# A change to a kernel

A Trainium2 kernel in Tile for eight cores. Each change is traced through the code before it is run; then its result is given, and at the end why.

## The inputs

From the reference program:

~~~python
D_MODEL = 1024
BATCH = 1
SEQ = 128
DEPTH = 1
DEC_BATCH = 1
DEC_SEQ = 512
PAST_LEN = 128
GRID_W = 64
N_HEADS = 8
QK_DIM = 64
V_DIM = 2 * QK_DIM
QK_COLS = N_HEADS * 2 * QK_DIM
V_COLS = N_HEADS * V_DIM
AXIS_DIM = QK_DIM // 2
ROPE_BASE = 10000.0
CONV_W = D_MODEL
CONV_K = 3
N_GROUPS = 4
EXPERTS_PER_GROUP = 4
N_EXPERTS = N_GROUPS * EXPERTS_PER_GROUP
TOP_K = 2
D_EXPERT = 512
Q_BLOCK = 128
IN_COLS = 3 * CONV_W + 2 * QK_COLS + V_COLS + 2 * D_MODEL
EPS = 1e-6
kernel_name = "hybrid_diffusion_conv_diffattn_hmoe_step"
_drawn_inputs = setup_float32
def setup_float32(seed: int = 0) -> dict:
    key = jax.random.key(0)
    ks = jax.random.split(key, 32)
    f32 = jnp.float32
    def nrm(k, shape, scale=1.0):
        return jax.random.normal(k, shape, f32) * scale
    d = D_MODEL
    return {
        "x_prompt": nrm(ks[0], (BATCH, SEQ, d)),
        "x_sample": nrm(ks[1], (DEC_BATCH, DEC_SEQ, d)),
        "cache_k": nrm(ks[2], (DEC_BATCH, DEPTH, PAST_LEN, N_HEADS, 2, QK_DIM)),
        "cache_v": nrm(ks[3], (DEC_BATCH, DEPTH, PAST_LEN, N_HEADS, V_DIM)),
        "c": nrm(ks[4], (DEC_BATCH, d)),
        "c_ctx": nrm(ks[5], (d,)),
        "w_ada": nrm(ks[6], (DEPTH, d, 6 * d), d ** -0.5),
        "b_ada": nrm(ks[7], (DEPTH, 6 * d), 0.02),
        "norm1_g": 1.0 + nrm(ks[8], (DEPTH, d), 0.02),
        "w_in": nrm(ks[9], (DEPTH, d, IN_COLS), d ** -0.5),
        "conv_w": nrm(ks[10], (DEPTH, CONV_K, CONV_W), CONV_K ** -0.5),
        "w_conv_out": nrm(ks[11], (DEPTH, CONV_W, d), CONV_W ** -0.5),
        "q_norm_g": 1.0 + nrm(ks[12], (DEPTH, QK_DIM), 0.02),
        "k_norm_g": 1.0 + nrm(ks[13], (DEPTH, QK_DIM), 0.02),
        "lambda_q1": nrm(ks[14], (DEPTH, QK_DIM), 0.1),
        "lambda_k1": nrm(ks[15], (DEPTH, QK_DIM), 0.1),
        "lambda_q2": nrm(ks[16], (DEPTH, QK_DIM), 0.1),
        "lambda_k2": nrm(ks[17], (DEPTH, QK_DIM), 0.1),
        "subln_g": 1.0 + nrm(ks[18], (DEPTH, V_DIM), 0.02),
        "w_attn_out": nrm(ks[19], (DEPTH, V_COLS, d), V_COLS ** -0.5),
        "w_o": nrm(ks[20], (DEPTH, d, d), d ** -0.5),
        "norm2_g": 1.0 + nrm(ks[21], (DEPTH, d), 0.02),
        "w_grp": nrm(ks[22], (DEPTH, d, N_GROUPS), d ** -0.5),
        "b_grp": nrm(ks[23], (DEPTH, N_GROUPS), 0.01),
        "w_exp": nrm(ks[24], (DEPTH, d, N_EXPERTS), d ** -0.5),
        "b_exp": nrm(ks[25], (DEPTH, N_EXPERTS), 0.01),
        "w1": nrm(ks[26], (DEPTH, N_EXPERTS, d, D_EXPERT), d ** -0.5),
        "w3": nrm(ks[27], (DEPTH, N_EXPERTS, d, D_EXPERT), d ** -0.5),
        "w2": nrm(ks[28], (DEPTH, N_EXPERTS, D_EXPERT, d), D_EXPERT ** -0.5),
    }
def setup_float32(seed=0):
    import zlib
    import numpy as np
    out = dict(_drawn_inputs(seed))
    spreads = {}
    factors = {'q_norm_g': 6.288,
     'k_norm_g': 2.826,
     'lambda_q1': 8.0,
     'lambda_q2': 4.457,
     'lambda_k2': 3.253,
     'subln_g': 13.319,
     'b_grp': 15.51,
     'b_exp': 14.283,
     'cache_k': 8.0,
     'cache_v': 8.0,
     'norm2_g': 3.943}
    for name, (base, spread) in spreads.items():
        noise = np.random.default_rng([zlib.crc32(name.encode()), seed]).standard_normal(out[name].shape)
        drawn = base * np.exp(spread * noise) if base else spread * noise
        out[name] = __import__('jax').numpy.asarray(drawn.astype(out[name].dtype))
    for name, factor in factors.items():
        out[name] = (out[name] * factor).astype(out[name].dtype)
    return out
def setup_inputs():
    return {k: jnp.asarray(v).astype(jnp.bfloat16) for k, v in setup_float32(0).items()}
~~~

## The kernel

This version passes the check below. Parts that the changes do not touch are left out, as marked.

~~~python
import numpy as np
import concourse.bass as bass
from concourse import mybir
from concourse.kernels.custom_comms.mesh import (
    tile_mesh_allgather_device as all_gather,
    tile_mesh_alltoall_device as all_to_all,
)
BF = mybir.dt.bfloat16
F16 = mybir.dt.float16
F32 = mybir.dt.float32
I32 = mybir.dt.int32
ACT = mybir.ActivationFunctionType
ALU = mybir.AluOpType
AX = mybir.AxisListType
GROUPS = [list(range(8))]
# ... lines 16 to 23 left out
def _rope_tables():
    inv = 1.0 / (10000.0 ** (np.arange(0, 32, 2, dtype=np.float32) / np.float32(32)))
    row = np.repeat(np.arange(8, dtype=np.float32), 64)
    col = np.tile(np.arange(64, dtype=np.float32), 8)
    ar = row[:, None] * inv[None, :]
    ac = col[:, None] * inv[None, :]
    cos = np.concatenate([np.cos(ar), np.cos(ar), np.cos(ac), np.cos(ac)], 1)
    sin = np.concatenate([-np.sin(ar), np.sin(ar), -np.sin(ac), np.sin(ac)], 1)
    both = np.stack([cos, sin], 1).astype(np.float32)
    return np.ascontiguousarray(both.reshape(4, 128, 2, 64).transpose(1, 0, 2, 3))
def kernel(tc, ins, outs):
    nc = tc.nc
    V, S, G, T, SY = nc.vector, nc.scalar, nc.gpsimd, nc.tensor, nc.sync
    PS = bass.MemoryType.PSUM
    def dep(later, earlier):
        tc.add_manual_dep(
            later.ins,
            earlier.ins.name,
            mybir.DependencyInfo(mybir.DependencyClass.Sync, mybir.DependencyReason.DATA),
            reason="load pacing",
        )
    S.preload_act_table_set("natural_log_exp_and_others")
    with tc.sbuf_pool(name="sb", bufs=1) as P:
        crow = P.tile([16, 128], BF, name="crow")
        SY.dma_start(out=crow[0:8, :], in_=ins["c_ctx"][:].rearrange("(t p) -> t p", p=128))
        S.dma_start(out=crow[8:16, :], in_=ins["c"][0].rearrange("(t p) -> t p", p=128))
# ... lines 50 to 60 left out
        xl.append(SY.dma_start(out=x[:, 4], in_=xv[:, 3]))
# ... lines 62 to 65 left out
        G.dma_start(out=vr[0:8, :], in_=ins["norm1_g"][0].rearrange("(t p) -> t p", p=128))
        G.dma_start(out=vr[8:16, :], in_=ins["norm2_g"][0].rearrange("(t p) -> t p", p=128))
        G.dma_start(out=vr[16:17, :], in_=ins["subln_g"][:])
# ... lines 69 to 84 left out
        wseg = P.tile([128, 5, 8, 128], BF, name="wseg", tag="wseg")
# ... lines 86 to 98 left out
        cv = P.tile([128, 128], BF, name="cv")
# ... lines 100 to 104 left out
        wa2 = P.tile([128, 8, 512], BF, name="wa2", tag="wa2")
        for q in range(2):
            paced.append(SY.dma_start(out=wa2[:, 4 * q : 4 * q + 4], in_=wav[:, 4 * q : 4 * q + 4, bass.ds(pid * 512 + 2048, 512)]))
        xo = P.tile([80, 1024], BF, name="xo")
# ... lines 109 to 121 left out
        big = {}
        def load_big(n):
            big[n] = P.tile([128, 8, 1024], BF, name=n + "_t", tag=n + "_t")
# ... lines 125 to 130 left out
        idb = P.tile([128, 128], BF, name="idb")
        G.memset(idb[:], 1.0)
        G.affine_select(out=idb[:], in_=idb[:], pattern=[[-1, 128]], compare_op=ALU.is_equal, fill=0.0, base=0, channel_multiplier=1)
        idf = P.tile([128, 128], F32, name="idf")
        G.memset(idf[:], 1.0)
        G.affine_select(out=idf[:], in_=idf[:], pattern=[[-1, 128]], compare_op=ALU.is_equal, fill=0.0, base=0, channel_multiplier=1)
        idh = P.tile([128, 128], F16, name="idh")
        V.tensor_copy(out=idh[:], in_=idf[:])
        upper = P.tile([128, 128], BF, name="upper")
        G.memset(upper[:], 1.0)
        G.affine_select(out=upper[:], in_=upper[:], pattern=[[1, 128]], compare_op=ALU.is_gt, fill=0.0, base=0, channel_multiplier=-1)
# ... lines 142 to 144 left out
        V.tensor_copy(out=ioh[:], in_=iof[:])
        onesb = P.tile([128, 128], BF, name="onesb")
        V.memset(onesb[:], 1.0)
        eps = P.tile([128, 1], F32, name="eps")
# ... lines 149 to 153 left out
        V.tensor_reduce(out=jsel[:], in_=idb[:].rearrange("p (r j) -> p j r", j=16), axis=AX.X, op=ALU.add)
# ... lines 155 to 159 left out
        qkh = P.tile([128, 2, 640], F16, name="qkh")
        qkl = P.tile([128, 2, 640], F16, name="qkl")
        ktc = P.tile([128, 128], BF, name="ktc")
        vt = P.tile([128, 5, 128], F16, name="vt")
        kvn = P.tile([128, 256], BF, name="kvn")
# ... lines 165 to 168 left out
        hhi, hlo = hboth[:, 0], hboth[:, 1]
        a1u = P.tile([128, 8, 80], F16, name="a1u")
        r1u = P.tile([128, 8, 80], F16, name="r1u")
        a2 = P.tile([128, 8, 3, 80], F16, name="a2")
# ... lines 173 to 176 left out
        def mod(seg):
            return modT[:, seg * 8 : seg * 8 + 8, :]
        ET = mybir.EngineType
        if True:
            with tc.tile_pool(name="wka", bufs=2) as W, tc.tile_pool(name="psA", bufs=1, space=PS) as A, tc.manual_schedule(
                engines={ET.PE, ET.DVE, ET.Activation, ET.Pool}
            ):
                def bank(i, shape, dt, name):
                    return A.tile(shape, dt, name=name, offset=i * 2048)
# ... lines 186 to 210 left out
                def gemv(wt, b0, n, bk, tag):
                    pm = bank(bk, [128, n, 4], F32, "pm" + tag)
                    for j in range(n):
                        for t in range(8):
                            T.matmul(pm[:, j], lhsT=wt[:, t, j * 128 : j * 128 + 128], rhs=scs[:, t], start=(t == 0), stop=False)
                        T.matmul(pm[:, j], lhsT=brow[:, b0 + j * 128 : b0 + j * 128 + 128], rhs=sel4[:], start=False, stop=True)
                    mlo = W.tile([128, n, 2], F32, name="mlo" + tag, bufs=1)
                    V.tensor_copy(out=mlo[:], in_=pm[:, :, 2:4])
                    mm = P.tile([128, n, 2], F32, name="mmine" + tag)
                    V.tensor_tensor(out=mm[:], in0=pm[:, :, 0:2], in1=mlo[:], op=ALU.add)
                    return mm
                def mod_gather(mm, lo, hi):
                    all_gather(
                        tc,
                        modT[:, lo:hi].rearrange("p (r j) v -> p r (j v)", r=8),
                        mm[:].rearrange("p j v -> p (j v)"),
                        "R P F -> S P R F",
                        replica_groups=GROUPS,
                    )
                ss = W.tile([128, 6], F32, name="ss", bufs=1)
                rstd = W.tile([128, 5], F32, name="rstd", bufs=1)
                dg = P.tile([128, 5, 2, 128], F16, name="dg", tag="dg")
# ... lines 233 to 258 left out
                def evac(b, on_act, lo=0, hi=8):
                    dst = xnT[:, lo:hi, b * 128 : b * 128 + 128]
                    if on_act:
                        S.activation(out=dst, in_=flipped[b][:, lo:hi], func=ACT.Copy)
                    else:
                        V.tensor_copy(out=dst, in_=flipped[b][:, lo:hi])
# ... lines 265 to 277 left out
                pv2 = bank(4, [128, 20], BF, "pv2")
                T.transpose(pv2[:], vr[:], idb[0:20, 0:20])
# ... lines 280 to 284 left out
                mod_gather(gemv(wa1, 0, 2, 7, "a"), 0, 16)
# ... lines 286 to 297 left out
                V.scalar_tensor_tensor(
                    out=gs1[:], in0=mod(1), scalar=1.0, in1=vc[:, 0:8].unsqueeze(2).to_broadcast([128, 8, 2]), op0=ALU.add, op1=ALU.mult
                )
                sh1 = mod(0)
                gq32 = W.tile([128, 2, 64], F32, name="gq32", bufs=1)
                G.tensor_scalar(out=gq32[:, 0], in0=gqk[:, 0], scalar1=0.125, scalar2=None, op0=ALU.mult)
                G.tensor_copy(out=gq32[:, 1], in_=gqk[:, 1])
                cg = P.tile([128, 4, 2, 64], F32, name="cg")
                sg = P.tile([128, 4, 2, 2, 64], F32, name="sg", tag="wa1")
                def tables():
                    for i in range(2):
                        G.tensor_tensor(
                            out=cg[:, :, i], in0=tab[:, :, 0], in1=gq32[:, i].unsqueeze(1).to_broadcast([128, 4, 64]), op=ALU.mult
# ... lines 311 to 314 left out
                        for h in range(2):
                            G.tensor_tensor(
                                out=o5[:, :, :, h],
                                in0=t5[:, :, :, h],
                                in1=g5[:, :, 1 - h].unsqueeze(1).to_broadcast([128, 4, 2, 16]),
                                op=ALU.mult,
                            )
                    G.tensor_copy(out=sg[:, :, :, 1], in_=sg[:, :, :, 0])
                acc = {}
                for b in range(5):
                    acc[b] = bank(4 if b == 0 else b - 1, [128, 384], F32, f"acc{b}")
                def qkv_mm(b, t):
                    T.matmul(acc[b][:], lhsT=hhi[:, t, b * 128 : b * 128 + 128], rhs=wqkv[:, t], start=(t == 0), stop=False, skip_group_check=True)
                    T.matmul(acc[b][:, 0:256], lhsT=hlo[:, t, b * 128 : b * 128 + 128], rhs=wqkv[:, t, 0:256], start=False, stop=(t == 7), skip_group_check=True)
                tables()
                lm = W.tile([128, 2, 64], F32, name="lm", bufs=1)
                G.tensor_tensor(out=lm[:], in0=lamv[:, 0::2], in1=lamv[:, 1::2], op=ALU.mult)
                LATE = 5
                for t in range(8):
                    h32 = W.tile([128, 640], F32, name="h32", bufs=4)
                    for v, lo, hi in ((1, 128, 640), (0, 0, 128)):
                        src = xnT[:, t, lo:hi]
                        S.activation(out=hhi[:, t, lo:hi], in_=src, func=ACT.Identity, scale=gs1[:, t, v : v + 1], bias=sh1[:, t, v : v + 1])
                        V.tensor_scalar(out=h32[:, lo:hi], in0=src, scalar1=gs1[:, t, v : v + 1], scalar2=sh1[:, t, v : v + 1], op0=ALU.mult, op1=ALU.add)
                    E = G if t in (1, 3, 5) else V
                    E.tensor_tensor(out=hlo[:, t], in0=h32[:], in1=hhi[:, t], op=ALU.subtract)
                    if t < LATE:
                        for b in (1, 2, 3, 4, 0):
                            qkv_mm(b, t)
                ls = W.tile([128, 2], F32, name="ls", bufs=1)
                V.tensor_reduce(out=ls[:], in_=lm[:], axis=AX.X, op=ALU.add)
                S.activation(out=ls[:], in_=ls[:], func=ACT.Exp)
                V.tensor_tensor(out=neglam[:], in0=ls[:, 1:2], in1=ls[:, 0:1], op=ALU.subtract)
                V.tensor_scalar(out=neglam[:], in0=neglam[:], scalar1=-0.2, scalar2=None, op0=ALU.add)
# ... lines 349 to 369 stand in the diff
                    cos = gq32[:] if b == 0 else cg[:, b - 1]
                    V.tensor_tensor(out=cs[:], in0=a4, in1=cos.unsqueeze(2).to_broadcast([128, 2, 2, 64]), op=ALU.mult)
                    if b:
                        rot = W.tile([128, 256], F32, name="rot")
                        i6 = ac[:, 0:256].rearrange("p (y h d) -> p y h d", y=8, h=2)
                        o6 = rot[:].rearrange("p (y h d) -> p y h d", y=8, h=2)
# ... lines 376 to 395 stand in the diff
                    S.activation(out=qkh[:, :, sl], in_=pq[:], func=ACT.Copy)
                    V.tensor_tensor(out=qkl[:, :, sl], in0=pq[:], in1=qkh[:, :, sl], op=ALU.subtract)
                def perm(ap_dst, b0, nb):
                    return ap_dst.rearrange("p s (b j) -> p b s j", b=5)[:, b0 : b0 + nb]
                def nat(ap_src, nb):
                    return ap_src.rearrange("p (b s j) -> p b s j", b=nb, s=8)
# ... lines 402 to 407 stand in the diff
                cw = vc[:, 17:20]
                egs = {}
                def piece(i, z, lo, n):
                    hi = lo + n
                    if i == 0:
                        S.activation(out=ccs[:, lo:hi], in_=z, func=ACT.Copy)
                    elif i == 1:
# ... lines 415 to 423 stand in the diff
                            V.tensor_tensor(out=perm(a1u[:], a // 128, nb), in0=nat(z[:, a - lo : e - lo], nb), in1=nat(ct[:, o : o + e - a], nb), op=ALU.mult)
                    else:
                        if lo == 0:
                            egs[i] = W.tile([128, 640], F32, name="egt", tag="eg")
# ... lines 428 to 438 stand in the diff
                                T.matmul(z[:], lhsT=wseg[:, i, t], rhs=hhi[:, t, lo:hi], start=(t == 0), stop=(t == 7))
# ... lines 440 to 446 stand in the diff
                        n = next(filler, None)
                        if n is None:
                            return
                        units -= n
                def late(b):
# ... lines 452 to 492 stand in the diff
                        nm = W.tile([128, 1], F32, name="nm", bufs=4)
                        V.tensor_reduce(out=nm[:], in_=sc_[b][c][:, 0:n], axis=AX.X, op=ALU.max, negate=True)
# ... lines 495 to 500 stand in the diff
                    rd = W.tile([128, 2], F32, name="rd", bufs=4)
                    V.reciprocal(out=rd[:, 0:1], in_=dsum[:, b, 1:2])
                    V.tensor_scalar(out=rd[:, 0:1], in0=rd[:, 0:1], scalar1=dsum[:, b, 0:1], scalar2=neglam[:], op0=ALU.mult, op1=ALU.mult)
                    V.tensor_scalar(out=deps[:, b : b + 1], in0=dsum[:, b, 0:1], scalar1=dsum[:, b, 0:1], scalar2=EPS, op0=ALU.mult, op1=ALU.mult)
                    am = W.tile([128, 640], F16, name="am")
                    V.scalar_tensor_tensor(out=am[:, 0:n], in0=pr_[b][1][:, 0:n], scalar=rd[:, 0:1], in1=pr_[b][0][:, 0:n], op0=ALU.mult, op1=ALU.add)
# ... lines 507 to 513 stand in the diff
                        T.transpose(pa[:, j], am_[b][:, j * 128 : j * 128 + 128], idh[:])
                    aT = W.tile([128, 5, 128], F16, name="aT")
                    S.activation(out=aT[:, 0:nk], in_=pa[:, 0:nk], func=ACT.Copy)
                    aT_[b] = aT
                    if prev is not None:
# ... lines 519 to 525 stand in the diff
                    po_[b] = po
                def subln(b):
                    po = po_[b]
                    os_ = W.tile([128, 2], F32, name="os_", bufs=4)
                    oj = W.tile([128, 128], F32, name="oj")
                    S.activation(out=oj[:], in_=po[:, 0:128], func=ACT.Square, accum_out=os_[:, 0:1])
                    S.activation(out=os_[:, 0:1], in_=os_[:, 0:1], func=ACT.Ln, scale=1.0 / 128, bias=deps[:, b : b + 1])
                    S.activation(out=os_[:, 0:1], in_=os_[:, 0:1], func=ACT.Exp, scale=-0.5)
                    return os_
                def shrink(b, os_):
                    on = W.tile([128, 128], F16, name="on")
                    V.tensor_scalar(out=on[:], in0=po_[b][:, 0:128], scalar1=os_[:, 0:1], scalar2=None, op0=ALU.mult)
                    return on
                def settle(b, pt):
                    S.activation(
                        out=a2[:, :, 0, b * 16 : b * 16 + 16],
                        in_=pt.rearrange("p (s j) -> p s j", s=8),
                        func=ACT.Copy,
                        scale=sub8[:],
                    )
                own = {}
                def per_token(src, tag, bufs):
                    e = W.tile([128, 8, 80], F32, name="ptk", tag=tag, bufs=bufs)
                    for v, lo, n in ((0, 0, 16), (1, 16, 64)):
                        G.tensor_copy(out=e[:, :, lo : lo + n], in_=src[:, :, v : v + 1].to_broadcast([128, 8, n]))
                    return e
                def own_setup():
                    gs2 = P.tile([128, 8, 2], F32, name="gs2")
                    G.tensor_scalar(out=gs2[:], in0=mod(4), scalar1=1.0, scalar2=None, op0=ALU.add)
                    G.tensor_tensor(out=gs2[:], in0=gs2[:], in1=vc[:, 8:16].unsqueeze(2).to_broadcast([128, 8, 2]), op=ALU.mult)
                    own["g1"] = per_token(mod(2), "h32", 4)
                    own["gs2"] = per_token(gs2[:], "h32", 4)
                def rows(src, dst, bk):
                    pr_ = bank(bk, [80, 1024], F32, "rows")
# ... lines 560 to 622 stand in the diff
                    for e in range(2):
                        wv = src[0, e].rearrange("(t p) c -> p t c", p=128)
                        for q in range(2):
                            h = n // 2
                            paced.append(SY.dma_start(out=dst[:, e, q * h : q * h + h], in_=wv[:, q * h : q * h + h]))
                def proj(w, rhs_of, bk):
                    z = [bank(bk + i, [128, 4, 80], F32, f"zp{i}") for i in range(2)]
                    for i in range(8):
                        for t in range(8):
                            T.matmul(
                                z[i // 4][:, i % 4],
                                lhsT=w[:, t, i * 128 : i * 128 + 128],
                                rhs=rhs_of(t),
                                start=(t == 0),
                                stop=(t == 7),
# ... lines 638 to 645 stand in the diff
                G.tensor_tensor(out=shl[:], in0=own["sh2"][:], in1=shh[:], op=ALU.subtract)
                pk = bank(5, [80, 20], F32, "pk")
                def route_mm(dst, pair):
                    for i, hh in enumerate(pair):
                        for t in range(8):
                            T.matmul(dst[:], lhsT=hh[:, t], rhs=wr[:, t], start=(i == 0 and t == 0), stop=(i == 1 and t == 7))
                route_mm(pk, (shh, shl))
                lgc = W.tile([80, 20], F32, name="lgc", bufs=1)
                V.tensor_tensor(out=lgc[:], in0=pk[:], in1=rb[:], op=ALU.add)
                m1 = W.tile([128, 8, 80], F32, name="m1", tag="h32", bufs=4)
                m2 = W.tile([128, 8, 80], F32, name="m2", tag="h32", bufs=4)
                mx = W.tile([128, 8, 80], F16, name="mx", tag="pe", bufs=4)
                for i, hs in enumerate(HALF):
                    V.tensor_tensor(out=m1[:, hs], in0=zy[i][:], in1=r2[:, hs, 1], op=ALU.mult)
                za = proj(big["w_attn_out"], lambda t: r2[:, t, 0], 0)
                for i, hs in enumerate(HALF):
                    last = V.tensor_tensor(out=m2[:, hs], in0=za[i][:], in1=r2[:, hs, 2], op=ALU.mult)
                    V.tensor_tensor(out=mx[:, hs], in0=m1[:, hs], in1=m2[:, hs], op=ALU.add)
                w3t = P.tile([128, 2, 8, 512], BF, name="w3t", tag="rh")
                for e in range(2):
# ... lines 666 to 673 stand in the diff
                zo = [bank(6 + i, [128, 4, 80], F32, f"zo{i}") for i in range(2)]
                for t in range(8):
                    for i in range(8):
                        T.matmul(
                            zo[i // 4][:, i % 4],
                            lhsT=big["w_o"][:, t, i * 128 : i * 128 + 128],
                            rhs=mx[:, t],
                            start=(t == 0 and i % 4 == 0),
                            stop=(t == 7),
                            skip_group_check=True,
                        )
                sq2 = W.tile([128, 8, 80], BF, name="sq2", tag="pe", bufs=4)
                xg_ = W.tile([128, 8, 80], F32, name="xg_", tag="eg")
                xgh = W.tile([128, 8, 80], F16, name="xgh", tag="am")
                xgl = W.tile([128, 8, 80], F16, name="xgl", tag="am")
                pst = bank(2, [80, 1], F32, "pst")
                ph = bank(4, [80, 1024], F16, "ph")
                for i, hs in enumerate(HALF):
                    V.tensor_tensor(out=x2[:, hs], in0=zo[i][:], in1=own["g1"][:, hs], op=ALU.mult)
                    V.tensor_tensor(out=x2[:, hs], in0=x2[:, hs], in1=own["xoT"][:, hs], op=ALU.add)
                    S.activation(out=sq2[:, hs], in_=x2[:, hs], func=ACT.Square)
                    V.tensor_tensor(out=xg_[:, hs], in0=x2[:, hs], in1=own["gs2"][:, hs], op=ALU.mult)
                    S.activation(out=xgh[:, hs], in_=xg_[:, hs], func=ACT.Copy)
                    G.tensor_tensor(out=xgl[:, hs], in0=xg_[:, hs], in1=xgh[:, hs], op=ALU.subtract)
                    for t in range(4 * i, 4 * i + 4):
                        T.matmul(pst[:], lhsT=sq2[:, t], rhs=onesb[:, 0:1], start=(t == 0), stop=(t == 7))
                    for t in range(4 * i, 4 * i + 4):
                        T.transpose(ph[:, t * 128 : t * 128 + 128], xgh[:, t], idh[:])
                r2d = W.tile([80, 1], F32, name="r2d", bufs=1)
                S.activation(out=r2d[:], in_=pst[:], func=ACT.Ln, scale=1.0 / 1024, bias=eps[0:80])
                S.activation(out=r2d[:], in_=r2d[:], func=ACT.Exp, scale=-0.5)
                def norm_rows(h):
                    hs = slice(h * 512, h * 512 + 512)
                    V.scalar_tensor_tensor(out=h2tm[:, hs], in0=ph[:, hs], scalar=r2d[:], in1=own["sh2tm"][:, hs], op0=ALU.mult, op1=ALU.add)
                norm_rows(0)
                pl = bank(3, [80, 20], F32, "pl")
                route_mm(pl, (xgh, xgl))
                lg = W.tile([80, 20], F32, name="lg", bufs=1)
                V.scalar_tensor_tensor(out=lg[:], in0=pl[:], scalar=r2d[:], in1=lgc[:], op0=ALU.mult, op1=ALU.add)
                gm = W.tile([80, 4], F32, name="gm", bufs=1)
                V.tensor_reduce(out=gm[:, 1:2], in_=lg[:, 0:4], axis=AX.X, op=ALU.max, negate=True)
                ge = W.tile([80, 4], F32, name="ge", bufs=1)
                S.activation(out=ge[:], in_=lg[:, 0:4], func=ACT.Exp, bias=gm[:, 1:2], accum_out=gm[:, 2:3])
                go = W.tile([80, 4], F32, name="go", bufs=1)
                V.tensor_scalar(out=go[:], in0=lg[:, 0:4], scalar1=gm[:, 1:2], scalar2=0.0, op0=ALU.add, op1=ALU.is_lt)
                em = W.tile([80, 16], F32, name="em", bufs=1)
                V.scalar_tensor_tensor(
                    out=em[:].rearrange("p (g e) -> p g e", g=4),
                    in0=go[:].unsqueeze(2).to_broadcast([80, 4, 4]),
                    scalar=-1e30,
                    in1=lg[:, 4:20].rearrange("p (g e) -> p g e", g=4),
                    op0=ALU.mult,
                    op1=ALU.add,
# ... lines 727 to 730 left out
                V.tensor_scalar(out=ng[:, 0:1], in0=tv[:, 0:1], scalar1=-1.0, scalar2=None, op0=ALU.mult)
                ee = W.tile([80, 16], F32, name="ee", bufs=1)
                S.activation(out=ng[:, 1:2], in_=tv[:, 1:2], func=ACT.Exp, bias=ng[:, 0:1])
                S.activation(out=ee[:], in_=em[:], func=ACT.Exp, bias=ng[:, 0:1])
                norm_rows(1)
                V.tensor_scalar(out=ng[:, 2:3], in0=ng[:, 1:2], scalar1=1.0, scalar2=gm[:, 2:3], op0=ALU.add, op1=ALU.mult)
                V.reciprocal(out=ng[:, 3:4], in_=ng[:, 2:3])
                V.scalar_tensor_tensor(out=comb[:], in0=em[:], scalar=tv[:, 1:2], in1=ee[:], op0=ALU.is_ge, op1=ALU.mult)
                V.tensor_scalar(out=comb[:], in0=comb[:], scalar1=ng[:, 3:4], scalar2=None, op0=ALU.mult)
                S.preload_act_table_set("silu_and_others")
                x2tm = P.tile([80, 1024], F32, name="x2tm", tag="wa1")
                px2 = rows(x2, None, 0)
                S.activation(out=x2tm[:], in_=px2[:], func=ACT.Copy)
                warm(4)
                g2tm = own["g2tm"]
                hall = P.tile([128, 5, 1024], F16, name="hall", tag="w_attn_out_t")
                call = P.tile([128, 5, 2], F32, name="call")
                with tc.collective(replica_groups=GROUPS, shared_outs=[hall[:], call[:]], sems=3) as cc:
# ... lines 749 to 756 left out
                ov = P.tile([128, 5, 1024], BF, name="ov", tag="wseg")
                G.memset(ov[:], 0.0)
        yb = P.tile([128, 5, 1024], BF, name="yb", tag="w_o_t")
        kv_all = P.tile([128, 8, 256], BF, name="kv_all", tag="wa2")
        all_gather(tc, kv_all[:], kvn[:], "R P F -> S P R F", replica_groups=GROUPS)
# ... lines 762 to 768 left out
        with tc.tile_pool(name="wm", bufs=2, reuse_waits="tile") as W, tc.tile_pool(name="psM", bufs=1, space=PS, reuse_waits="tile") as M:
# ... lines 770 to 815 left out
                py = M.tile([128, 1024], F32, name="py", tag="x", bufs=2)
# ... lines 817 to 856 left out
            for h in range(2):
                hs = slice(h * 512, h * 512 + 512)
                scatter(ys, gts, yb, h)
                with tc.collective(replica_groups=GROUPS, shared_outs=[yr[:, :, hs]], sems=1) as cc:
                    i1 = cc.remote_dma_broadcast_einops(yr[:, :, hs], yb[:, :, hs], remote_sem=cc.sems[0], rearrange="R (S j) b f -> S (R j) b f", sizes={"b": 5})
                    cc.wait_inc(cc.sems[0], i1, acquire=[yr[:, :, hs]])
            for h in range(2):
# ... lines 864 to 870 left out
                with tc.collective(replica_groups=GROUPS, shared_outs=[og[:, :, hs]], sems=1) as cc:
# ... lines 872 to 876 left out
~~~

## The check

Each version is built for the chip and then run in the instruction-level simulator with its race detector on. The run must end, and the outputs must be finite and agree with the reference within bounds. A version can fail by a data race, a semaphore race, a deadlock, NaN or inf, wrong values, a read of memory that it has not written, or a refusal by the build. The simulator fills memory that was never written with NaN and refuses most reads of bytes that still belong to an earlier tile. Tile gives a tile its slot at its first write; tiles of one tag take their slots in the order in which the code first writes them, while other ready work may be reordered; a deadlock over slots is found when the kernel is built.

## Change 1, to the kernel above

~~~diff
--- before.py
+++ after.py
@@ -349,21 +349,29 @@
                 pc = bank(6, [128, 128], BF, "pc")
                 T.transpose(pc[:], ck[:].rearrange("p c d -> p (c d)"), idb[:])
                 V.tensor_copy(out=ktc[:], in_=pc[:])
-                qf_ = {}
+                qf_, cs_, qr_ = {}, {}, {}
                 sub8 = W.tile([128, 1], F32, name="sub8", bufs=1)
                 V.tensor_scalar(out=sub8[:], in0=vc[:, 16:17], scalar1=0.8, scalar2=None, op0=ALU.mult)
-                def stats(b):
-                    ac = acc[b]
-                    S.activation(out=vt[:, b], in_=ac[:, 256:384], func=ACT.Copy)
+                def sqr(b):
                     sq = W.tile([128, 256], F32, name="sq", bufs=1)
+                    S.activation(out=sq[:], in_=acc[b][:, 0:256], func=ACT.Square, scale=0.125)
                     qs = W.tile([128, 4], F32, name="qs")
-                    for i in range(4):
-                        S.activation(out=sq[:, i * 64 : i * 64 + 64], in_=ac[:, i * 64 : i * 64 + 64], func=ACT.Square, accum_out=qs[:, i : i + 1])
+                    V.tensor_reduce(out=qs[:], in_=sq[:].rearrange("p (a d) -> p a d", a=4), axis=AX.X, op=ALU.add)
+                    qr_[b] = qs
+                def norm(b):
                     qr = W.tile([128, 4], F32, name="qr")
-                    S.activation(out=qr[:], in_=qs[:], func=ACT.Ln, scale=1.0 / 64, bias=eps[:])
+                    S.activation(out=qr[:], in_=qr_[b][:], func=ACT.Ln, bias=eps[:])
                     S.activation(out=qr[:], in_=qr[:], func=ACT.Exp, scale=-0.5)
-                    return qr
-                def rope(b, qr):
+                    S.activation(out=vt[:, b], in_=acc[b][:, 256:384], func=ACT.Copy)
+                    qf = W.tile([128, 256], F32, name="qf")
+                    G.tensor_tensor(
+                        out=qf[:].rearrange("p (a d) -> p a d", a=4),
+                        in0=cs_[b][:].rearrange("p a c d -> p (a c) d"),
+                        in1=qr[:].unsqueeze(2).to_broadcast([128, 4, 64]),
+                        op=ALU.mult,
+                    )
+                    qf_[b] = qf
+                def rope(b):
                     ac = acc[b]
                     a4 = ac[:, 0:256].rearrange("p (a c d) -> p a c d", a=2, c=2)
                     cs = W.tile([128, 2, 2, 64], F32, name="cs")
@@ -376,20 +384,11 @@
                         s6 = sg[:, b - 1].rearrange("p a c (x h d) -> p (a c x) h d", x=2, h=2)
                         for h in range(2):
                             V.tensor_tensor(out=o6[:, :, h], in0=i6[:, :, 1 - h], in1=s6[:, :, h], op=ALU.mult)
-                        V.tensor_tensor(out=cs[:].rearrange("p a c d -> p (a c d)"), in0=cs[:].rearrange("p a c d -> p (a c d)"), in1=rot[:], op=ALU.add)
-                    qf = W.tile([128, 256], F32, name="qf")
-                    G.tensor_tensor(
-                        out=qf[:].rearrange("p (a d) -> p a d", a=4),
-                        in0=cs[:].rearrange("p a c d -> p (a c) d"),
-                        in1=qr[:].unsqueeze(2).to_broadcast([128, 4, 64]),
-                        op=ALU.mult,
-                    )
-                    if b == 0:
-                        G.tensor_copy(out=kvn[:, 0:128], in_=qf[:, 128:256])
-                        V.tensor_copy(out=kvn[:, 128:256], in_=ac[:, 256:384])
-                    qf_[b] = qf
+                        flat = cs[:].rearrange("p a c d -> p (a c d)")
+                        G.tensor_tensor(out=flat, in0=flat, in1=rot[:], op=ALU.add)
+                    cs_[b] = cs
                 def swing(b):
-                    pq = bank(4 if b % 2 else 5, [128, 2, 128], F32, "pq")
+                    pq = bank(4 if b == 1 else 5, [128, 2, 128], F32, "pq")
                     for i in range(2):
                         T.transpose(pq[:, i], qf_[b][:, i * 128 : i * 128 + 128], idf[:])
                     sl = slice(b * 128, b * 128 + 128)
@@ -402,6 +401,7 @@
                 ccs = W.tile([128, 640], F32, name="ccs", tag="eg")
                 cp = W.tile([128, 644], F32, name="cp", tag="h32", bufs=4)
                 ct = W.tile([128, 642], F32, name="ct", tag="h32", bufs=4)
+                cu = W.tile([128, 642], F32, name="cu", tag="h32", bufs=4)
                 G.memset(cp[:, 0:1], 0.0)
                 G.memset(cp[:, 129:131], 0.0)
                 G.memset(cp[:, 643:644], 0.0)
@@ -415,9 +415,10 @@
                         for a, e, o in ((0, 128, 1), (128, 256, 131)) if lo == 0 else ((256, 640, 259),):
                             V.tensor_tensor(out=cp[:, o : o + e - a], in0=z[:, a - lo : e - lo], in1=ccs[:, a:e], op=ALU.mult)
                         if lo:
-                            V.tensor_scalar(out=ct[:], in0=cp[:, 0:642], scalar1=cw[:, 0:1], scalar2=None, op0=ALU.mult)
+                            G.tensor_scalar(out=ct[:], in0=cp[:, 0:642], scalar1=cw[:, 0:1], scalar2=None, op0=ALU.mult)
                             for k in (1, 2):
-                                V.scalar_tensor_tensor(out=ct[:], in0=cp[:, k : k + 642], scalar=cw[:, k : k + 1], in1=ct[:], op0=ALU.mult, op1=ALU.add)
+                                G.tensor_scalar(out=cu[:], in0=cp[:, k : k + 642], scalar1=cw[:, k : k + 1], scalar2=None, op0=ALU.mult)
+                                G.tensor_tensor(out=ct[:], in0=ct[:], in1=cu[:], op=ALU.add)
                     elif i == 2:
                         for a, e, o in ((0, 128, 0), (128, 256, 130)) if lo == 0 else ((256, 640, 258),):
                             nb = (e - a) // 128
@@ -428,11 +429,19 @@
                         eg = egs[i]
                         S.activation(out=eg[:, lo:hi], in_=z, func=ACT.Exp, scale=-1.0)
                         if lo:
-                            V.tensor_scalar(out=eg[:], in0=eg[:], scalar1=1e18, scalar2=1.0, op0=ALU.min, op1=ALU.add)
-                            S.activation(out=eg[:], in_=eg[:], func=ACT.Ln)
-                            S.activation(out=perm(a2[:, :, i - 2], 0, 5), in_=nat(eg[:], 5), func=ACT.Exp, scale=-1.0)
+                            deferred.append(lambda: gate(i, eg))
+                def gate(i, eg):
+                    V.tensor_scalar(out=eg[:], in0=eg[:], scalar1=1e18, scalar2=1.0, op0=ALU.min, op1=ALU.add)
+                    S.activation(out=eg[:], in_=eg[:], func=ACT.Ln)
+                    S.activation(out=perm(a2[:, :, i - 2], 0, 5), in_=nat(eg[:], 5), func=ACT.Exp, scale=-1.0)
+                deferred = []
+                def flush():
+                    while deferred:
+                        deferred.pop(0)()
                 def filler_steps():
-                    for i in range(5):
+                    for i in (0, 1, 3, 2, 4):
+                        if i == 2:
+                            yield from gemv_b()
                         for bk, lo, hi in ((6, 0, 256), (7, 256, 640)):
                             z = bank(bk, [128, hi - lo], F32, f"z{bk}")
                             for t in range(8):
@@ -440,7 +449,13 @@
                                 if t < 7:
                                     yield (hi - lo) / 128
                             piece(i, z[:], lo, hi - lo)
+                            if i == 2 and lo:
+                                all_to_all(tc, r1u[:], a1u[:], replica_groups=GROUPS)
                             yield (hi - lo) / 128
+                def gemv_b():
+                    mm2 = gemv(wa2, 256, 4, 6, "b")
+                    mod_gather(mm2, 16, 48)
+                    yield 28
                 filler = filler_steps()
                 def fill(units):
                     while units > 0:
@@ -452,41 +467,68 @@
                     for t in range(LATE, 8):
                         qkv_mm(b, t)
                 late(0)
-                rope(0, stats(0))
+                sqr(0)
                 late(1)
-                rope(1, stats(1))
+                rope(0)
+                sqr(1)
+                norm(0)
                 late(2)
-                rope(2, stats(2))
+                rope(1)
+                sqr(2)
+                norm(1)
+                G.tensor_copy(out=kvn[:, 0:128], in_=qf_[0][:, 128:256])
+                V.tensor_copy(out=kvn[:, 128:256], in_=acc[0][:, 256:384])
                 late(3)
-                rope(3, stats(3))
                 swing(0)
+                rope(2)
+                sqr(3)
+                norm(2)
                 late(4)
                 swing(1)
+                rope(3)
+                sqr(4)
+                norm(3)
                 fill(16)
-                rope(4, stats(4))
                 swing(2)
-                fill(12)
-                swing(3)
-                fill(24)
-                swing(4)
+                rope(4)
+                norm(4)
                 dsum = W.tile([128, 5, 2], F32, name="dsum", bufs=1)
                 deps = W.tile([128, 5], F32, name="deps", bufs=1)
-                sc_, pr_, am_, aT_, po_, _ = {}, {}, {}, {}, {}, {}
+                sc_, pr_, am_, aT_, po_ = {}, {}, {}, {}, {}
+                wide, five = [], []
                 def scores(b):
                     qsl = slice(b * 128, b * 128 + 128)
                     ksl = slice(128, 640) if b else slice(0, 128)
                     nk_ = 512 if b else 128
-                    sc_[b] = [bank(2 * c, [128, 640], F32, f"sc{c}") for c in range(2)]
-                    for k, (ql, kr) in enumerate(((qkh, qkh), (qkl, qkh), (qkh, qkl))):
-                        for c in range(2):
-                            r = slice(c * 64, c * 64 + 64)
-                            T.matmul(sc_[b][c][:, 0:nk_], lhsT=ql[r, 0, qsl], rhs=kr[r, 1, ksl], start=(k == 0), stop=(k == 2))
-                    if b:
-                        for k, ql in enumerate((qkh, qkl)):
-                            for c in range(2):
-                                r = slice(c * 64, c * 64 + 64)
-                                T.matmul(sc_[b][c][:, 512:640], lhsT=ql[r, 0, qsl], rhs=ktc[r, :], start=(k == 0), stop=(k == 1))
-                def softmax(b):
+                    base = b % 2 * 1280
+                    if b == 0:
+                        st = bank(4, [128, 2, 128], F32, "sc0")
+                        sc_[b] = [st[:, c] for c in range(2)]
+                    else:
+                        if b == 1:
+                            wide.append(bank(0, [128, 2560], F32, "sc"))
+                        sc_[b] = [wide[0][:, base + c * 640 : base + c * 640 + 640] for c in range(2)]
+                    opened = set()
+                    todo = [[], []]
+                    for c in range(2):
+                        r = slice(c * 64, c * 64 + 64)
+                        o0 = base + c * 640 if b else c * 128
+                        cuts = [lo for lo in (0, *range(-o0 % 512, nk_, 512)) if lo < nk_]
+                        cuts = sorted(set(cuts)) + [nk_]
+                        for ql, kr in ((qkh, qkh), (qkl, qkh), (qkh, qkl)):
+                            for lo, hi in zip(cuts, cuts[1:]):
+                                todo[c].append((c, lo, hi, ql[r, 0, qsl], kr[r, 1, ksl.start + lo : ksl.start + hi]))
+                        if b:
+                            for ql in (qkh, qkl):
+                                todo[c].append((c, 512, 640, ql[r, 0, qsl], ktc[r, :]))
+                    while todo[0] or todo[1]:
+                        for q in todo:
+                            if q:
+                                c, lo, hi, l_, r_ = q.pop(0)
+                                bk = (base + c * 640 + lo) // 512 if b else 0
+                                T.matmul(sc_[b][c][:, lo:hi], lhsT=l_, rhs=r_, start=bk not in opened, stop=True, skip_group_check=True)
+                                opened.add(bk)
+                def softmax(b, mid=None):
                     n = 640 if b else 128
                     pr = []
                     for c in range(2):
@@ -495,6 +537,8 @@
                         pe = W.tile([128, 640], F16, name="pe", bufs=4)
                         S.activation(out=pe[:, 0:n], in_=sc_[b][c][:, 0:n], func=ACT.Exp, bias=nm[:], accum_out=dsum[:, b, c : c + 1])
                         pr.append(pe)
+                        if c == 0 and mid is not None:
+                            mid()
                     pr_[b] = pr
                 def blend(b):
                     n = 640 if b else 128
@@ -507,7 +551,9 @@
                     am_[b] = am
                 def turn(b, prev=None):
                     nk = 5 if b else 1
-                    pa = bank(4, [128, 6, 128], F16, "pa")
+                    if not five:
+                        five.append(bank(5, [128, 1024], F16, "five"))
+                    pa = five[0][:, 0:768].rearrange("p (j k) -> p j k", j=6)
                     if prev is not None:
                         T.transpose(pa[:, 5], ons[prev][:], idh[:])
                     for j in range(nk):
@@ -519,7 +565,9 @@
                         settle(prev, pa[:, 5])
                 def values(b):
                     nk = 5 if b else 1
-                    po = bank(5, [128, 128], F32, "po")
+                    if not five:
+                        five.append(bank(5, [128, 1024], F16, "five"))
+                    po = five[0][:, 768:1024].bitcast(F32)
                     for j in range(nk):
                         rhs = vt[:, 0] if b == 0 else (vt[:, j + 1] if j < 4 else cv[:])
                         T.matmul(po[:, 0:128], lhsT=aT_[b][:, j], rhs=rhs, start=(j == 0), stop=(j == nk - 1))
@@ -560,63 +608,70 @@
                     for t in range(8):
                         T.transpose(pr_[:, t * 128 : t * 128 + 128], src[:, t], idf[:])
                     return pr_
-                def own_rows():
-                    own["sh2"] = per_token(mod(3), "eg", 2)
-                    own["psh"] = rows(own["sh2"], None, 0)
-                    own["sh2tm"] = P.tile([80, 1024], F32, name="sh2tm", tag="wa2")
-                    V.tensor_copy(out=own["sh2tm"][:], in_=own["psh"][:])
-                    own["g2"] = per_token(mod(5), "eg", 2)
-                    own["pg2"] = rows(own["g2"], None, 6)
-                    own["g2tm"] = P.tile([80, 1024], F32, name="g2tm")
-                    px = bank(5, [128, 8, 80], BF, "px")
-                    for t in range(8):
-                        T.transpose(px[:, t], xo[:, t * 128 : t * 128 + 128], idb[0:80, 0:80])
-                    own["xoT"] = P.tile([128, 8, 80], F32, name="xoT", tag="dg")
-                    V.tensor_copy(out=own["xoT"][:], in_=px[:])
+                def own_rows(k):
+                    if k == 0:
+                        own["sh2"] = per_token(mod(3), "eg", 2)
+                        own["psh"] = rows(own["sh2"], None, 3)
+                    elif k == 1:
+                        own["g2"] = per_token(mod(5), "eg", 2)
+                        own["pg2"] = rows(own["g2"], None, 0)
+                        own["px"] = bank(2, [128, 8, 80], BF, "px")
+                        for t in range(8):
+                            T.transpose(own["px"][:, t], xo[:, t * 128 : t * 128 + 128], idb[0:80, 0:80])
+                    else:
+                        own["sh2tm"] = P.tile([80, 1024], F32, name="sh2tm", tag="wa2")
+                        V.tensor_copy(out=own["sh2tm"][:], in_=own["psh"][:])
+                        own["g2tm"] = P.tile([80, 1024], F32, name="g2tm")
+                        S.activation(out=own["g2tm"][:], in_=own["pg2"][:], func=ACT.Copy)
+                        own["xoT"] = P.tile([128, 8, 80], F32, name="xoT", tag="dg")
+                        V.tensor_copy(out=own["xoT"][:], in_=own["px"][:])
                 ons = {}
                 scores(0)
-                fill(12)
+                fill(24)
                 softmax(0)
+                swing(3)
                 fill(16)
+                swing(4)
                 scores(1)
-                blend(0)
-                softmax(1)
-                fill(24)
-                turn(0)
-                fill(16)
-                all_to_all(tc, r1u[:], a1u[:], replica_groups=GROUPS)
-                for b in range(1, 5):
-                    values(b - 1)
+                for b in range(5):
+                    if b:
+                        values(b - 1)
+                    if b < 3:
+                        scores(b + 2)
+                    os_ = []
+                    sub = (lambda: os_.append(subln(b - 1))) if b else None
                     if b < 4:
-                        scores(b + 1)
+                        softmax(b + 1, sub)
+                    elif b:
+                        sub()
                     blend(b)
-                    os_ = subln(b - 1)
-                    if b < 4:
-                        softmax(b + 1)
-                    ons[b - 1] = shrink(b - 1, os_)
+                    if b:
+                        ons[b - 1] = shrink(b - 1, os_[0])
+                    if b == 3:
+                        own_setup()
+                    fill((24, 24, 16, 16, 0)[b])
+                    if b == 4:
+                        own_rows(0)
                     turn(b, b - 2 if b > 1 else None)
-                    fill(24 if b % 2 else 16)
-                    if b == 1:
-                        mm2 = gemv(wa2, 256, 4, 5, "b")
-                        mod_gather(mm2, 16, 48)
-                    if b == 2:
-                        own_setup()
+                    flush()
+                    fill((16, 28, 24, 24, 0)[b])
+                    flush()
+                pa = bank(6, [128, 128], F16, "pb")
+                T.transpose(pa[:], ons[3][:], idh[:])
+                settle(3, pa[:])
                 values(4)
-                pa = bank(4, [128, 2, 128], F16, "pb")
-                T.transpose(pa[:, 0], ons[3][:], idh[:])
-                settle(3, pa[:, 0])
-                fill(200)
                 on4 = shrink(4, subln(4))
-                own_rows()
-                pa = bank(4, [128, 2, 128], F16, "pb")
-                T.transpose(pa[:, 0], on4[:], idh[:])
-                settle(4, pa[:, 0])
+                own_rows(1)
+                pa = bank(7, [128, 128], F16, "pb")
+                T.transpose(pa[:], on4[:], idh[:])
+                settle(4, pa[:])
                 all_to_all(
                     tc,
                     r2[:].rearrange("p r a t -> p r (a t)"),
                     a2[:].rearrange("p r a t -> p r (a t)"),
                     replica_groups=GROUPS,
                 )
+                own_rows(2)
                 load_big("w_o")
                 w2t = P.tile([128, 2, 4, 1024], BF, name="w2t", tag="rx")
                 for src, dst, n in ((ins["w1"], w1t, 8), (ins["w2"], w2t, 4)):
@@ -638,8 +693,7 @@
                             )
                     return z
                 HALF = (slice(0, 4), slice(4, 8))
-                zy = proj(big["w_conv_out"], lambda t: r1u[:, t], 2)
-                S.activation(out=own["g2tm"][:], in_=own["pg2"][:], func=ACT.Copy)
+                zy = proj(big["w_conv_out"], lambda t: r1u[:, t], 6)
                 shh = W.tile([128, 8, 80], F16, name="shh", tag="pe", bufs=4)
                 S.activation(out=shh[:], in_=own["sh2"][:], func=ACT.Copy)
                 shl = W.tile([128, 8, 80], F16, name="shl", tag="pe", bufs=4)
@@ -666,8 +720,7 @@
                     wv = ins["w3"][0, e].rearrange("(t p) c -> p t c", p=128)
                     for q in range(2):
                         d = SY.dma_start(out=w3t[:, e, q * 4 : q * 4 + 4], in_=wv[:, q * 4 : q * 4 + 4])
-                        if e == 0 and q == 0:
-                            dep(d, last)
+                        dep(d, last)
                         paced.append(d)
                 for i in range(2, len(paced)):
                     dep(paced[i], paced[i - 2])
~~~

### Trace

1. The hunks in order.
   - Stats and rope are split into `sqr`, `norm` and `rope`, using tags `sq`, `qs`, `qr`, `qf`, `cs` and dicts `cs_`, `qr_`. The rope add moves to GpSimd.
   - `swing` puts `pq` in bank 4 only for b=1, else in bank 5.
   - `cu` joins tag `h32`, and the conv taps move to GpSimd.
   - Gates are deferred. Filler order becomes 0,1,3,2,4, with `gemv_b` (bank 6) and the first `all_to_all` inside it.
   - The prologue is reordered.
   - `scores` uses `sc0` in bank 4 and one `wide` tile over banks 0-4, with new start flags and interleaving.
   - `softmax` gains `mid`. `turn` and `values` share `five` in bank 5.
   - `own_rows` is split in three (banks 3, 0, 2). The main loop is rewritten, `proj` moves to bank 6, and every w3 DMA gets `dep(d, last)`.

2. Norm arithmetic. `scale=0.125` inside Square gives x²/64, and a four-way sum over 64 replaces `scale=1.0 / 64`. The values agree. The `G` operands `cs`, `rot`, `qr`, `qf`, `cp`, `ct`, `cu` and `cw` are in SBUF. `acc` is read only by `S` and `V`, so GpSimd touches no PSUM.

3. Slots in the prologue, two per tag. The order is sqr0, rope0, sqr1, norm0, rope1, sqr2, norm1, swing0, rope2, sqr3, norm2, swing1, rope3, sqr4, norm3, swing2, rope4, norm4.
   - `qs`: sqr2 needs the slot of `qr_[0]`, last read in norm0, which is earlier.
   - `cs`: `blank` shares the tag and is read until `warm(4)`, so one slot is left: rope2 needs `cs_[1]`, read in norm1. rope4 needs `cs_[3]`, read in norm3.
   - `qf`: norm2 needs `qf_[0]`, read by the kvn copy and swing0, both earlier. norm4 needs `qf_[2]`, read by swing2. `qf_[3]` and `qf_[4]` then hold both slots until swing3 and swing4.
   - No cycle appears.

4. Does the filler finish before its consumers? Each i yields 16+24=40 units, so 200, plus 28 for `gemv_b`, gives 228. The fills ask for 16+24+16=56, then 80 and 92, which is 228, and each fill consumes at least its request. `gemv_b` stands after 120 units: 56+24+16=96 at the end of b=0, 120 after the first fill of b=1, then `fill(28)` runs it. `own_setup` at b=3 therefore follows `mod_gather(mm2, 16, 48)`. The last gate is queued by the last step in b=3, and `flush()` follows that fill.

5. Tag `eg` has two slots: `ccs`, eg3, eg4, sh2, g2, `xg_`. eg4 takes the slot of `ccs`, dead after piece 1. sh2 and g2 come after both gates. Tag `h32` has four: `cp`, `ct`, `cu`, g1, gs2, m1, m2. By m1 only g1 and gs2 live. The deferred lambda captures `i` and `eg` of one call of `piece`, so late binding does no harm. `sub` runs within its own iteration.

6. Bank 5. `five` holds pa in f16 columns 0-767 and po in 768-1023, that is 512 bytes or 128 fp32. Can a start in `values` or a transpose break a sum? `values` issues its matmuls consecutively, and the transposes lie wholly before or after that group, so clearing bits costs no open sum. swing4 precedes turn(0), so `five` opens after the last `pq` there.

7. Banks 0-4. `wide` is 2560 fp32 = 10240 bytes, five banks. It opens in scores(1), after norm4 has read `acc[4]` in bank 3 and softmax(0) has read `sc0` in bank 4. `own_rows(0)` uses banks 3-4 after softmax(4); `pg2` (0-1) and `px` (2) are read in `own_rows(2)`, before `za` and `pst` reuse those banks.

8. Start flags in `scores`.
   - b=0: `bk` is 0 throughout. c=0 starts and clears bank 4, then c=1 in columns 128-255 finds its bits clear and overwrites.
   - b=1: base is 1280. c=0 has o0=1280 and cuts 0,256,512. c=1 has o0=1920 and cuts 0,128,512. No matmul crosses a bank, and each bank starts once.
   - b=2: bank 2 is shared with the columns of b=1. The start clears bits but not data, and the group of b=1 is complete.
   - The sums come out right if the writes land one after another.

9. Do they land one after another? The operands are `ql[r, 0, qsl]` with `r = slice(c * 64, c * 64 + 64)`: partitions 0-63 for c=0 and 64-127 for c=1. These are two different row tiles of the array. The Trainium skill's tensor engine page says matmuls in distinct row groups run concurrently, starting about 4 ns apart. The skill's PSUM page says different row tiles cannot access one PSUM bank at the same time, that the hardware does not arbitrate, and that two such writes into one bank × quadrant raise `PSUM_COLLISION`.

10. The loop for b=0, by hand. `todo[0]` and `todo[1]` each hold three entries, 0-128. The `while` pops c0, c1, c0, c1, c0, c1. All six write bank 4 on all 128 partitions: c=0 to bytes 0-511, c=1 to 512-1023. Disjoint columns do not help, since the conflict is per bank and quadrant. Neighbouring matmuls lie in opposite row tiles, with no evacuation or other work between them.

11. The loop for b=1. The pops give c0 columns 1280-1535 (bank 2), c1 1920-2047 (bank 3), c0 1536-1791 (bank 3), c1 2048-2431 (bank 4). The second and third are adjacent, in bank 3, from opposite row tiles. For b=2, c0 512-639 and c1 640-1023 are both in bank 1. b=3 repeats the layout of b=1, and b=4 that of b=2.

12. Does a dependency close it? Before the change, `bank(2 * c, [128, 640], F32, f"sc{c}")` gave c=0 banks 0-1 and c=1 banks 2-3, so the row tiles never met. Now both are slices of one tile. Tile serializes two different engines on a bank, but two TensorE instructions get queue order only, which suffices except across row tiles. `skip_group_check=True` concerns accumulation groups and adds no wait. No `dep` stands between these matmuls. The question stays open and becomes the fault.

13. The rest, briefly. `pe` has four slots: at most pr of b and b+1 live, since blend(b-1) precedes softmax(b+1). `on` has two: shrink(2) follows turn(2, 0), which reads `ons[0]`. `dep(d, last)` points at an earlier vector op and closes no cycle.

14. Weighing. Slots, filler counts, start flags and bank reuse close. What remains is certain in issue order: scores(0) places alternating matmuls of two row tiles in bank 4 with nothing ordering their writes, and b=1 to 4 repeat it in banks 1 and 3. It is met before any output is compared. The forecast is a PSUM bank conflict, with the remaining doubt being whether the check models row-tile overlap.

Verdict before the run: it fails with a data race (chance of passing: 25 in 100).

### Result

The version failed with a data race.

~~~text
concourse.bass_interp.WorkerRaceCondition: Worker process crashed during simulation: 1 (exit code 1), 2 (exit code 1), 3 (exit code 1), 4 (exit code 1), 5 (exit code 1), 6 (exit code 1), 7 (exit code 1), 8 (exit code 1)
Worker 1 raised bass_rust.PsumBankConflict: PSUM bank conflict (core 0): PE WRITE(sc0_691) and the earlier PE WRITE(sc0_691) both use PSUM bank 4, partitions 0-31, and nothing orders them: the earlier instruction is PE instruction #422 and engine PE is only synchronized with PE instructions through #402. PSUM collision: two Tensor Engine matmuls from different row tiles (stationary operands at SBUF partitions 0 and 64, tiling mode 64x128) write the same PSUM bank quadrant (partitions 0-127 and 0-127) without ordering. The PE array runs different row tiles of one tiling mode concurrently; on tr [cut]
Prior Instruction I-692 :  PE Matmult wait:S[DVE_88]>=79 out=[dt.float32@sc0_691_set:[[256, 128], [1, 128]]] in=[dt.float16@qkh_202_set+640:[[1280, 64], [1, 128]], dt.float16@qkh_202_set:[[1280, 64], [1, 128]]] start_tensor_calc=True stop_tensor_calc=True tile_size=(64, 128) tile_position=(0, 0) ldweights=False  layer=timed_kernel
Current Instruction I-693 :  PE Matmult out=[dt.float32@sc0_691_set+128:[[256, 128], [1, 128]]] in=[dt.float16@qkh_202_set+82560:[[1280, 64], [1, 128]], dt.float16@qkh_202_set+81920:[[1280, 64], [1, 128]]] start_tensor_calc=False stop_tensor_calc=True tile_size=(64, 128) tile_position=(64, 0) ldweights=False  layer=timed_kernel
Prior Instruction Traceback:
File "kernel.py", line 629, in kernel
scores(0)
File "kernel.py", line 529, in scores
T.matmul(sc_[b][c][:, lo:hi], lhsT=l_, rhs=r_, start=bk not in opened, stop=True, skip_group_check=True)
~~~

## Trying a fix

Steps 9 to 12 found it: instruction #422, at `tile_position=(0, 0)`, and I-693, at `(64, 0)`, write `sc0_691` in bank 4. Each `c` needs its own banks; shared bank 2 also needs an evacuation between `scores(1)` and `scores(2)`.

~~~diff
--- before.py
+++ after.py
@@ -501,17 +501,16 @@
                     ksl = slice(128, 640) if b else slice(0, 128)
                     nk_ = 512 if b else 128
-                    base = b % 2 * 1280
+                    base = b % 2 * 640
                     if b == 0:
-                        st = bank(4, [128, 2, 128], F32, "sc0")
-                        sc_[b] = [st[:, c] for c in range(2)]
+                        sc_[b] = [bank(4 - 4 * c, [128, 128], F32, f"sc{c}") for c in range(2)]
                     else:
                         if b == 1:
                             wide.append(bank(0, [128, 2560], F32, "sc"))
-                        sc_[b] = [wide[0][:, base + c * 640 : base + c * 640 + 640] for c in range(2)]
+                        sc_[b] = [wide[0][:, base + c * 1280 : base + c * 1280 + 640] for c in range(2)]
                     opened = set()
                     todo = [[], []]
                     for c in range(2):
                         r = slice(c * 64, c * 64 + 64)
-                        o0 = base + c * 640 if b else c * 128
+                        o0 = base + c * 1280
                         cuts = [lo for lo in (0, *range(-o0 % 512, nk_, 512)) if lo < nk_]
                         cuts = sorted(set(cuts)) + [nk_]
@@ -526,5 +525,5 @@
                             if q:
                                 c, lo, hi, l_, r_ = q.pop(0)
-                                bk = (base + c * 640 + lo) // 512 if b else 0
+                                bk = (base + c * 1280 + lo) // 512
                                 T.matmul(sc_[b][c][:, lo:hi], lhsT=l_, rhs=r_, start=bk not in opened, stop=True, skip_group_check=True)
                                 opened.add(bk)
@@ -637,8 +636,8 @@
                     if b:
                         values(b - 1)
-                    if b < 3:
+                    if 0 < b < 3:
                         scores(b + 2)
                     os_ = []
-                    sub = (lambda: os_.append(subln(b - 1))) if b else None
+                    sub = (lambda: os_.append(subln(b - 1))) if b else (lambda: scores(2))
                     if b < 4:
                         softmax(b + 1, sub)
~~~

Within a block the row tiles now use banks 4 and 0, then 1-2 and 3-4 for odd `b`, or 0-1 and 2-3 for even `b`. Across blocks only bank 2 mixes them; `scores(2)` follows the first evacuation of `scores(1)`, and later blocks follow `values`, which waits behind the softmax reads. No matmul crosses a bank. The remaining risks are bank-level waits that prove narrower than assumed, and a hidden later fault in tile placement or numerics. Chance of passing: 72 in 100.

The patched version passed the check.

The run confirms the patched score layout as a whole; no chip ran it, and no run tested the moved `scores(2)` alone. The patch cures the fault. It gives up issuing `scores(2)` ahead of `softmax(1)`. The forecast's "only bank 2 mixes them" holds for blocks 1 to 4. From b=0, banks 0 and 4 also change row tile, ordered because `wide` waits for the reads in `softmax(0)`. The forecast's reason for later blocks is incomplete: `scores(3)` is issued before `softmax(2)` reads block 2. What orders it behind `scores(2)` in bank 2 is `values(0)`, which waits for the copy into `aT`; that copy waits for the transposes of `turn(0)`, issued after `scores(2)`. `scores(4)` stands behind `scores(3)` in the same way, through `turn(1)` and `values(1)`.

## Why change 1 failed

The rule that decides the case stands in the Trainium skill's PSUM page: different row tiles must not write one bank at the same time, and software has to keep them apart, since queue order does not. Before the change `bank(2 * c, [128, 640], F32, f"sc{c}")` protected these lines: it kept each half in banks of its own. A chip would be harmed too: the page reports error 1004, or silently wrong sums for very narrow outputs.

The trace in hindsight. The forecast was right, by the right cause. Steps 9, 10 and 12 decided it, and they hold.

Step 3's "two per tag" does not hold for `sq`, which has `bufs=1`; each `sqr` reduces its `sq` at once, so the conclusion stands.

Step 11 looks only inside one block. In the failing layout c=0 of b=1 and c=1 of b=2 also share bank 2, and `scores(2)` follows `scores(1)` with no evacuation between them, so the conflict crosses blocks as well.

The doubt in step 14, whether the check models row-tile overlap, is settled: it does. The failing run stopped before the conflicts of b=1 to 4. The patched version ran to the end and passed, which bears out the trace's findings on slots, filler, bank 5 and `own_rows`. It changed the columns and start flags that step 8 recounts, so it does not test those.

To carry over. When a change packs several matmul outputs into one PSUM tile or interleaves their issue, compare the start partitions of the stationary operands: outputs from different row tiles of one tiling mode that would write the same PSUM bank quadrant need separate banks, a wait or an explicit drain, even where their columns are disjoint.
